# A change to a kernel

A Trainium2 kernel in Tile. Each change is traced through the code before it is run; then its result is given, and at the end why.

## The inputs

From the reference program:

~~~python
D_MODEL = 1024
BATCH = 1
SEQ = 1024
DEPTH = 2
DEC_BATCH = 1
DEC_SEQ = 32
PAST_LEN = 256
CHUNK = 64
N_A = DEPTH // 2
N_B = DEPTH - N_A
POOL_WINDOWS = (2, 4, 8, 16)
POOL_GROUP = D_MODEL // 8
POOL_WIDTH = 4 * POOL_GROUP
POOL_HIST = max(POOL_WINDOWS) - 1
N_DIFF_HEADS = 4
DIFF_HEAD_DIM = D_MODEL // 16
DIFF_V_DIM = 2 * DIFF_HEAD_DIM
DIFF_Q_WIDTH = N_DIFF_HEADS * 2 * DIFF_HEAD_DIM
DIFF_OUT_WIDTH = N_DIFF_HEADS * DIFF_V_DIM
N_MEM = 256
N_MEM_HEADS = 4
MEM_HEAD_DIM = D_MODEL // 8
MEM_WIDTH = N_MEM_HEADS * MEM_HEAD_DIM
MIX_IN = POOL_WIDTH + MEM_WIDTH
MIX_OUT = POOL_WIDTH + MEM_WIDTH
D_FF = 4 * D_MODEL
Q_BLOCK = 128
EPS = 1e-6
kernel_name = "yoco_pool_diffattn_streaming_step"
_drawn_inputs = setup_inputs
def setup_inputs(seed: int = 0) -> dict:
    key = jax.random.key(seed)
    ks = iter(jax.random.split(key, 32))
    f32 = jnp.float32
    nrm = lambda shape, s=1.0: jax.random.normal(next(ks), shape, f32) * s
    gain = lambda shape: 1.0 + 0.05 * jax.random.normal(next(ks), shape, f32)
    return {
        "x_prompt": nrm((BATCH, SEQ, D_MODEL)),
        "x_sample": nrm((DEC_BATCH, DEC_SEQ, D_MODEL)),
        "mem_prompt": nrm((BATCH, N_MEM, D_MODEL)),
        "cache_k": nrm((DEC_BATCH, PAST_LEN, N_DIFF_HEADS, DIFF_V_DIM)),
        "cache_v": nrm((DEC_BATCH, PAST_LEN, N_DIFF_HEADS, DIFF_V_DIM)),
        "cache_mem_k": nrm((DEPTH, DEC_BATCH, N_MEM, N_MEM_HEADS, MEM_HEAD_DIM)),
        "cache_mem_v": nrm((DEPTH, DEC_BATCH, N_MEM, N_MEM_HEADS, MEM_HEAD_DIM)),
        "state_pool": nrm((N_A, DEC_BATCH, POOL_HIST, POOL_WIDTH)),
        "g_attn": gain((DEPTH, D_MODEL)),
        "w_in": nrm((DEPTH, D_MODEL, MIX_IN), D_MODEL ** -0.5),
        "w_out": nrm((DEPTH, MIX_OUT, D_MODEL), MIX_OUT ** -0.5),
        "g_mem": gain((DEPTH, D_MODEL)),
        "w_mem_kv": nrm((DEPTH, D_MODEL, 2 * MEM_WIDTH), D_MODEL ** -0.5),
        "g_ffn": gain((DEPTH, D_MODEL)),
        "w_ff1": nrm((DEPTH, D_MODEL, D_FF), D_MODEL ** -0.5),
        "w_ff2": nrm((DEPTH, D_FF, D_MODEL), D_FF ** -0.5),
        "w_pool": nrm((N_A, 4, POOL_GROUP, POOL_GROUP), POOL_GROUP ** -0.5),
        "pool_scale": gain((N_A, POOL_WIDTH)),
        "lambda_qk": nrm((N_B, 4, DIFF_HEAD_DIM), 0.1),
        "g_subln": gain((N_B, DIFF_V_DIM)),
        "g_kv": gain((D_MODEL,)),
        "w_kv": nrm((D_MODEL, 2 * N_DIFF_HEADS * DIFF_V_DIM), D_MODEL ** -0.5),
        "g_final": gain((D_MODEL,)),
    }
def setup_inputs(seed=0):
    import zlib
    import numpy as np
    out = dict(_drawn_inputs(seed))
    spreads = {}
    factors = {'g_subln': 4.257}
    for name, (base, spread) in spreads.items():
        noise = np.random.default_rng([zlib.crc32(name.encode()), seed]).standard_normal(out[name].shape)
        drawn = base * np.exp(spread * noise) if base else spread * noise
        out[name] = __import__('jax').numpy.asarray(drawn.astype(out[name].dtype))
    for name, factor in factors.items():
        out[name] = (out[name] * factor).astype(out[name].dtype)
    return out
~~~

## The kernel

This version passes the check below. Parts that the changes do not touch are left out, as marked.

~~~python
import math
from contextlib import ExitStack
import numpy as np
import concourse.bass as bass
import concourse.tile as tile
from concourse import mybir
F32 = mybir.dt.float32
F32R = mybir.dt.float32r
AF = mybir.ActivationFunctionType
ALU = mybir.AluOpType
AX = mybir.AxisListType
D = 1024
SEQ = 1024
NS = 32
NT = SEQ + NS
GW = 352
NG = 3
C = 8
# ... lines 19 to 22 left out
SC_MEM = 128.0 ** -0.5
SC_DIFF = 64.0 ** -0.5
NB = 16
NW = 8
NRAW = 6
# ... lines 28 to 34 left out
class Kern:
    def __init__(self, ctx, tc, t):
        self.ctx, self.tc, self.nc, self.t = ctx, tc, tc.nc, t
    def mm3(self, ps, ah, al, bh, bl, first, last, more=False):
        mm = self.nc.tensor.matmul
        mm(ps, lhsT=ah, rhs=bh, start=first, stop=False, skip_group_check=more)
        mm(ps, lhsT=ah, rhs=bl, start=False, stop=False, skip_group_check=more)
        self.last_mm = mm(ps, lhsT=al, rhs=bh, start=False, stop=last, skip_group_check=more)
    def split(self, hi, lo, src, lo_eng=None):
        self.nc.scalar.copy(hi, src)
        (lo_eng or self.nc.vector).tensor_tensor(lo, src, hi.bitcast(F32), ALU.subtract)
# ... lines 46 to 70 left out
    def raw_tile(self, src):
        raw = self.wpool.tile([128, 4, 128], F32, tag="wraw", name="wraw", bufs=NRAW)
        self.nc.sync.dma_start(raw.rearrange("p a b -> p (a b)"), src)
        return raw
    def weight_load(self):
# ... lines 76 to 78 left out
        if w is None:
            self.wstop = True
        else:
            self.wraw.append(([self.raw_tile(w[0][:, 512 * a:512 * a + 512]) for a in range(2)],) + w[1:])
    def part(self, src, eng):
# ... lines 84 to 86 left out
        self.nc.scalar.copy(hi, src)
        eng.tensor_tensor(lo, src, hi.bitcast(F32), ALU.subtract)
        return hi, lo
    def weight_split(self):
        nc = self.nc
        if not self.wraw:
            self.weight_load()
        if not self.wraw:
            return
        raws, gcol, eng = self.wraw.pop(0)
        if gcol is not None:
            for a, raw in enumerate(raws):
                g = self.gains[:, gcol + 4 * a:gcol + 4 * a + 4].unsqueeze(2).broadcast_to([128, 4, 128])
                nc.gpsimd.tensor_tensor(raw, raw, g, ALU.mult)
        self.wready.append([self.part(raw, eng) for raw in raws])
    def weight(self):
        while len(self.wready) < 1 + self.ahead:
            n = len(self.wready)
            self.weight_split()
            if len(self.wready) == n:
                break
        return self.wready.pop(0)
    def dense(self, ps, W, g, turn=False):
        steps = self.g_dense(ps, W, g)
        with self.tc.issue_after(self.last_mm.ins) if turn else ExitStack():
            next(steps)
        for _ in steps:
            pass
    def g_dense(self, ps, W, g, chunks=range(C)):
        for c in chunks:
            hi, lo = W[c // 4]
            self.mm3(ps, hi[:, c % 4, :], lo[:, c % 4, :], self.xh[g][:, c, :], self.xl[g][:, c, :],
                     c == 0, c == C - 1)
            yield 0.45
# ... lines 121 to 132 stand in the diff
        return self.psum.tile([128, 512], F32, tag="dn", name="dn", bufs=2)
    def sctile(self):
        return self.psum.tile([128, 1024], F32, tag="sc", name="sc", bufs=2)
    def alloc_x(self, g):
        h = self.xpool.tile([128, C, GW], F32R, tag=f"xh{g}", name=f"xh{g}")
        l = self.xpool.tile([128, C, GW], F32R, tag=f"xl{g}", name=f"xl{g}")
        self.xh[g], self.xl[g] = h, l
    def after(self, tiles, fn):
        self.pend.append([tiles, fn])
    def tick(self):
        due = [x for x in self.pend if x[0] <= 1]
        self.pend = [[n - 1, fn] for n, fn in self.pend if n > 1]
        for _, fn in due:
            fn()
    def sumsq_add(self, acc, x, first, pool, N=GW, tag="sq", eng=None):
# ... lines 148 to 153 left out
        (eng or nc.vector).tensor_tensor(acc, acc, sq, ALU.add)
    def rstd(self, acc, n, r, pool=None, tile=None, out=False):
        nc = self.nc
        N = r.shape[-1]
        ps = (tile or self.stile)()[:, :N]
        acc = acc if isinstance(acc, list) else [acc]
        for i, part in enumerate(acc):
            nc.tensor.matmul(ps, lhsT=self.ones, rhs=part, start=i == 0, stop=i == len(acc) - 1)
        y = (pool or self.base).tile([128, N], F32, tag="rs_y", name="rs_y", bufs=1)
        nc.scalar.activation(y, ps, AF.Ln, bias=self.epsc, scale=1.0 / n)
        nc.scalar.activation(y, y, AF.Exp, scale=-0.5)
        nc.scalar.activation(r, y, AF.Square)
        nc.vector.scalar_tensor_tensor(r, ps, n * EPS, r, ALU.add, ALU.mult)
        nc.vector.tensor_scalar(r, r, -0.5 / n, 1.5, ALU.mult, ALU.add)
        nc.vector.tensor_tensor(ps if out else r, r, y, ALU.mult)
        return ps
    def new_rs(self, g):
        self.rs[g] = self.xpool.tile([128, GW], F32, tag=f"rs{g}", name=f"rs{g}")
        return self.rs[g]
    def take(self, x, g, c, gcol=None, pool=(1, 3, 5)):
        h, lo = self.xh[g][:, c, :], self.xl[g][:, c, :]
        if gcol is None:
            self.split(h, lo, x, self.nc.gpsimd if c in pool else self.nc.vector)
            return
        gain = self.gains[:, gcol + c:gcol + c + 1]
        self.nc.scalar.mul(h, x, gain)
        self.nc.vector.scalar_tensor_tensor(lo, x, gain, h.bitcast(F32), ALU.mult, ALU.subtract)
    def setup(self):
        nc, t, ctx, tc = self.nc, self.t, self.ctx, self.tc
        self.done = set()
        self.pu, self.pend, self.last_exp, self.last_add = {}, [], None, None
        self.wlist, self.wraw, self.wready, self.ahead, self.wstop = self.weights(), [], [], 1, False
        self.base = ctx.enter_context(tc.tile_pool(name="base", bufs=1))
        self.dram = ctx.enter_context(tc.tile_pool(name="dram", bufs=1, space=bass.MemoryType.DRAM))
        self.wpool = ctx.enter_context(tc.tile_pool(name="wpool", bufs=1))
        self.wdest = self.wpool, NW
        self.xpool = ctx.enter_context(tc.tile_pool(name="xpool", bufs=1))
        self.xh, self.xl, self.rs = [None] * NG, [None] * NG, [None] * NG
# ... lines 192 to 199 left out
        self.oscr = [[self.dram.tile([128, NT], F32, name=f"oscr{l}{c}") for c in range(8)] for l in range(2)]
# ... lines 201 to 209 left out
            dt = b.tile([128, 384], F32, tag="os", name="dt", bufs=2)
# ... lines 211 to 214 left out
        lq = b.tile([128, 388], F32, tag="os", name="lq", bufs=2)
# ... lines 216 to 228 left out
        self.mx = p.tile([128, C, 256], F32, name="memx", tag="memx")
        self.nc.sync.dma_start(self.mx, self.t["mem"])
    def mem_rstd(self, p):
        self.mr = p.tile([128, 256], F32, tag="mr", name="mr")
        acc = p.tile([128, 256], F32, tag="mks", name="macc", bufs=2)
# ... lines 234 to 237 left out
        for _ in self.mem_gains(l, p):
            pass
    def mem_gains(self, l, p):
        nc = self.nc
        self.mh = p.tile([128, C, 256], F32R, tag="mh", name="mh")
        self.ml = p.tile([128, C, 256], F32R, tag="ml", name="ml")
# ... lines 244 to 253 left out
    def mem_kv(self, l, j, p):
        nc, t = self.nc, self.t
        W = self.weight()
        ps = self.dntile()[:, :256]
# ... lines 258 to 262 left out
        s = p.tile([128, 256], F32, tag="mks", name="mks", bufs=2)
# ... lines 264 to 274 left out
        s2 = p.tile([128, 2, 128], F32, tag="mvs", name="mvs", bufs=2)
# ... lines 276 to 278 left out
    def mem_project(self, l, h, p, out, qs, gate=()):
        nc = self.nc
        W = self.weight()
        for key in gate:
            yield from self.until(key)
        q = [self.qp.tile([128, 2, 512], F32R, tag="q", name="mq", bufs=self.nq) for a in range(2)]
        for g in range(NG):
            ps = self.dntile()[:, :GW]
            yield from self.g_dense(ps, W, g)
            qf = p.tile([128, GW], F32, tag="qf", name="qf", bufs=2)
            nc.vector.tensor_tensor(qf, ps, self.rs[g], ALU.mult)
            for a, lo, hi in ((0, 0, 512), (1, 512, SEQ)):
                lo, hi = max(lo, g * GW), min(hi, (g + 1) * GW)
                if lo < hi:
                    s = slice(lo - 512 * a, hi - 512 * a)
                    self.split(q[a][:, 0, s], q[a][:, 1, s], qf[:, lo - g * GW:hi - g * GW], nc.gpsimd)
            if g == NG - 1:
                nc.gpsimd.tensor_copy(qs[:, h, :], qf[:, GW - NS:])
        out[h] = q
    def mem_load_kv(self, l, h, p):
# ... lines 299 to 303 left out
        self.split(k[:, 0], k[:, 1], kr)
        vr = p.tile([128, 2, 128], F32, tag="mkr", name="mvr", bufs=1)
        nc.sync.dma_start(vr, self.vscr[l][h])
        self.split(v[:, 0], v[:, 1], vr)
        return k, v
    def mem_scores(self, p, kv, q, key):
        nc = self.nc
        k = kv[0]
        sc = self.sctile()
        for i in range(4):
            qc = slice(128 * i, 128 * i + 128)
# ... lines 315 to 317 left out
        pr, rs = self.softmax(p, sc, 128, 4, 256, SC_MEM)
        for i in range(4):
            v4 = pr[:, 256 * i:256 * i + 256]
            (nc.gpsimd if i % 2 else nc.vector).tensor_scalar(v4, v4, rs[:, i:i + 1], 1.0, ALU.mult, ALU.mult)
        self.mem_pr = pr
        self.done.add(key)
        yield 0.33
    def mem_values(self, l, h, half, p, kv, pr):
# ... lines 326 to 328 left out
        for a in range(2):
            pt = self.mmtile()
# ... lines 331 to 333 left out
            ph = p.tile([128, 512], F32R, tag="aTh", name="aTh", bufs=2)
            pl = p.tile([128, 512], F32R, tag="aTl", name="aTl", bufs=2)
            self.split(ph, pl, pt)
            parts.append((ph, pl))
            yield 0.6
        po = self.mmtile()
# ... lines 340 to 348 stand in the diff
        vc = self.qp.tile([128, 4, 2, 128], F32, tag="q", name="mvc", bufs=self.nq)
        nc.scalar.dma_start(kc, t["cmk"][l])
# ... lines 351 to 356 stand in the diff
        nc.gpsimd.tensor_scalar(pr, pr, rs[:, 0:1], 1.0, ALU.mult, ALU.mult)
        yield from self.wait(4)
        pt = self.mmtile()[:, :256]
        for a in range(2):
            nc.tensor.transpose(pt[:, 128 * a:128 * a + 128], pr[:, 128 * a:128 * a + 128], self.ident)
        aT = p.tile([128, 256], F32, tag="aTh", name="msT", bufs=2)
        nc.scalar.copy(aT, pt)
        yield from self.wait(2)
        po = self.mmtile()[:, :128]
        for h in range(4):
            for a in range(2):
                b = 128 * a + NS * h
                nc.tensor.matmul(po[:, NS * h:NS * h + NS], lhsT=vc[:, h, a, :], rhs=aT[:, b:b + NS],
# ... lines 370 to 377 stand in the diff
            self.need(fill, qq, h)
            with self.tc.issue_after(self.last_exp.ins) if self.last_exp else ExitStack():
# ... lines 380 to 385 stand in the diff
                yield from self.mem_scores(p, kv, qq[h][half], ("m", l, h, half))
                self.later(3, self.mem_values(l, h, half, p, kv, self.mem_pr))
    def until(self, key):
        while key not in self.done:
            yield None
    def wait(self, w):
# ... lines 392 to 394 left out
    def drive(self, units, fill, ratio):
        self.queue, self.side, self.round = [], [], 0
        for unit in units:
            while self.step(unit, fill, ratio):
                pass
        idle = iter(())
        while self.queue or self.side:
            self.step(idle, fill, ratio)
    def step(self, unit, fill, ratio):
        w = next(unit, None)
        alive = w is not None
        owed = w or 0.0
        while self.queue and self.queue[0][0] <= self.round:
            t = next(self.queue[0][1], None)
            if t is None:
# ... lines 410 to 413 left out
        for x in list(self.side):
            t = next(x, None)
            if t is None:
# ... lines 417 to 421 left out
        while owed > 0:
            t = next(fill, -1.0)
            if t is None or t < 0:
# ... lines 425 to 427 left out
    def weave(self, main, other):
        for i, w in enumerate(main):
# ... lines 430 to 432 left out
        for _ in other:
            pass
# ... lines 435 to 437 left out
    def later(self, rounds, gen):
        self.queue.append((self.round + rounds, gen))
    def need(self, fill, where, k):
        while k not in where:
            t = next(fill, 0.0)
            assert t is not None or k in where
    def softmax(self, p, sc, P, n, W, scale, tag="pA3"):
# ... lines 445 to 455 left out
    def pool_tile(self, g):
        nc, t = self.nc, self.t
        U = self.qp.tile([128, 30 + SEQ + NS], F32, tag="q", name="U", bufs=self.nq)
        nc.gpsimd.memset(U[:, 0:15], 0.0)
        if g > 1:
            nc.sync.dma_start(U[:, 15 + SEQ:30 + SEQ], t["hist"][g])
        return U
    def pool_dense(self, W, U, gg):
        ps = self.dntile()[:, :GW]
# ... lines 465 to 472 left out
    def pool_project(self, g, p):
        W = self.weight()
        U = self.pool_tile(g)
# ... lines 476 to 478 left out
    def pool_diff(self, g, p, U, out):
# ... lines 480 to 500 left out
        nc.vector.tensor_tensor(df[:, 15:14 + w], e[:, :w - 1], U[:, 15:14 + w], ALU.subtract)
        dh = self.qp.tile([128, NT], F32R, tag="q", name="dh", bufs=self.nq)
        dl = self.qp.tile([128, NT], F32R, tag="q", name="dl", bufs=self.nq)
        out[g] = (dh, dl)
        for lo, hi in ((0, 512), (512, SEQ)):
            self.split(dh[:, lo:hi], dl[:, lo:hi], df[:, 15 + lo:15 + hi])
            yield
        self.split(dh[:, SEQ:], dl[:, SEQ:], df[:, 30 + SEQ:])
    def pool_out(self, g, p, d):
# ... lines 510 to 512 left out
        for gg in range(NG):
            s = slice(gg * GW, (gg + 1) * GW)
            ps = self.mmtile()[:, :GW]
            self.mm3(ps, self.wph[:, g, :], self.wpl[:, g, :], dh[:, s], dl[:, s], True, True)
            o = p.tile([128, GW], F32, tag="os", name="po", bufs=2)
            nc.scalar.mul(o, ps, sc)
            nc.sync.dma_start(self.oscr[0][g][:, s], o)
            yield 0.45
    def mix0(self, U, mp):
        nc, t = self.nc, self.t
        with self.tc.tile_pool(name="att0", bufs=1, reuse_waits="tile") as p:
            qs = p.tile([128, 4, NS], F32, name="mqs")
            self.claim(p, (("qf", GW, 2), ("st", 16, 4), ("pA3", 1024, 2), ("aTh", 512, 2), ("aTl", 512, 2),
                           ("mkr", 256, 1), ("mk", 512, 1), ("mv", 512, 1), ("os", 512, 2)))
            self.icnt = p.tile([128, 16], F32, name="icnt")
            nc.sync.dma_start(self.icnt, t["icnt"])
            dd, qq = {}, {}
            wr = p.tile([128, 4, 128], F32, tag="pA3", name="wpr", bufs=2)
            self.wph = mp.tile([128, 4, 128], F32R, tag="wph", name="wph")
            self.wpl = mp.tile([128, 4, 128], F32R, tag="wpl", name="wpl")
            nc.sync.dma_start(wr, t["w_pool"])
            self.split(self.wph, self.wpl, wr)
            self.mem_load(mp)
            self.mix0_drive(p, mp, dd, qq, qs, U)
    def claim(self, p, tags):
        for tag, n, bufs in tags:
            p.tile([128, n], F32, tag=tag, name=tag, bufs=bufs)
    def mix0_drive(self, p, mp, dd, qq, qs, U):
        fill = self.fill0(p, mp, dd, qq, qs, U)
        self.drive([self.mem_unit(0, p, fill, qq, self.mem_sample(0, p, qs))], fill, 1.9)
        for w in fill:
            assert w is not None
    def fill0(self, p, mp, dd, qq, qs, U):
        def kv(*js):
            for j in js:
                yield from self.mem_kv(0, j, mp)
        yield from self.weave(self.pool_project(2, p), self.pool_diff(0, p, U[0], dd))
        yield from self.pool_out(0, p, dd[0])
        yield from self.weave(self.pool_project(3, p), self.mem_parts(mp))
        yield from self.weave(kv(0, 1, 2), self.pool_diff(1, p, U[1], dd))
        yield from self.pool_out(1, p, dd[1])
        yield from self.weave(kv(3, 4, 5), self.pool_diff(2, p, self.pu[2], dd))
        yield from self.pool_out(2, p, dd[2])
        yield from self.weave(kv(6, 7), self.pool_diff(3, p, self.pu[3], dd))
        yield from self.mem_project(0, 0, p, qq, qs)
        yield from self.pool_out(3, p, dd[3])
        yield from self.mem_project(0, 1, p, qq, qs)
        self.mem_gain(1, mp)
        for j in range(4):
# ... lines 562 to 570 stand in the diff
        kst = self.pd.tile([128, NT], F32, tag="kst", name="kst", bufs=1)
        for g in ORDER if h == 0 else range(NG):
            ps = self.dntile()[:, :GW]
            yield from self.g_dense(ps, W, g)
            nc.vector.tensor_tensor(kst[:, g * GW:(g + 1) * GW], ps, self.rs[g], ALU.mult)
        nc.sync.dma_start(t["kT"][h], kst)
        W = self.weight()
        if h:
            yield from self.until(("v", h - 1))
        vst = self.pd.tile([128, NT], F32, tag="vst", name="vst", bufs=1)
        for g in range(NG):
            ps = self.dntile()[:, :GW]
            yield from self.g_dense(ps, W, g)
            nc.vector.tensor_tensor(vst[:, g * GW:(g + 1) * GW], ps, self.rs[g], ALU.mult)
        nc.sync.dma_start(t["vT"][h], vst)
        W = self.weight()
        Q = []
        for g in range(NG):
            ps = self.dntile()[:, :GW]
            yield from self.g_dense(ps, W, g)
            qf = p.tile([128, GW], F32, tag="qf", name="qf", bufs=2)
            nc.vector.tensor_tensor(qf, ps, self.rs[g], ALU.mult)
            lo, end = g * GW, min((g + 1) * GW, SEQ)
            if h:
                yield from self.until(("s", h - 1, (end - 1) // 256))
            while lo < end:
                n = lo // 256
                hi = min(end, 256 * (n + 1))
                s = slice(lo - 256 * n, hi - 256 * n)
                if len(Q) == n:
                    Q.append(self.qp.tile([128, 2, 2, 256], F32R, tag="q", name="Q", bufs=self.nq))
                q = Q[n]
                for c in range(2):
                    b = slice(64 * c, 64 * c + 64)
                    self.split(q[b, c, 0, s], q[b, c, 1, s], qf[b, lo - g * GW:hi - g * GW], nc.gpsimd)
                lo = hi
                if hi == 256 * (n + 1):
                    qd = q.bitcast(F32)
                    for c in range(2):
                        b, o = slice(64 * c, 64 * c + 64), slice(64 - 64 * c, 128 - 64 * c)
                        nc.sync.dma_start(qd[o, c], qd[b, c])
            if g == NG - 1:
                nc.gpsimd.tensor_copy(smp["q"][:, h, :], qf[:, GW - NS:])
        out[h] = {"vst": vst, "kst": kst, "Q": Q}
    def diff_keys(self, h, d, p, smp):
# ... lines 616 to 619 left out
        for a in range(4):
            s = slice(256 * a, 256 * a + 256)
            nc.scalar.copy(KS[0:64, 0, s], kst[0:64, s])
            nc.scalar.copy(KS[64:128, 1, s], kst[64:128, s])
# ... lines 624 to 690 left out
    def diff_values(self, h, pair, p, d, A):
# ... lines 692 to 694 left out
        po = None
        for kk in range(0, nk + 2, 2):
            if kk:
                if po is None:
                    po = self.mmtile()[:, :256]
# ... lines 700 to 729 left out
    def diff_sample(self, p, smp):
# ... lines 731 to 745 left out
        nc.vector.tensor_tensor(sb.rearrange("p (a b) -> p a b", a=2),
                                sc.rearrange("p (a b) -> p a b", a=2)[:, :, :288],
                                self.dists.unsqueeze(1).broadcast_to([128, 2, 288]), ALU.add)
        pr, rs = self.softmax(self.pd, sb, 128, 2, 288, SC_DIFF, "pA2")
        nc.vector.tensor_scalar(rs[:, 1:2], rs[:, 1:2], self.lam, None, ALU.mult)
        self.combine(p, 128, 288, pr[:, 0:288], pr[:, 288:576], rs[:, 0:1], rs[:, 1:2])
        yield from self.wait(5)
        pt = self.mmtile()
        for a in range(2):
            nc.tensor.transpose(pt[:, 128 * a:128 * a + 128], pr[:, 128 * a:128 * a + 128], self.ident)
        nc.tensor.transpose(pt[:NS, 256:384], pr[:, 256:288], self.ident)
        aT = p.tile([128, 384], F32, tag="aTh", name="dsT", bufs=2)
        nc.scalar.copy(aT[:, :256], pt[:, :256])
        nc.scalar.copy(aT[:NS, 256:], pt[:NS, 256:384])
        yield from self.wait(2)
        po = self.mmtile()[:, :128]
        for h in range(4):
            o = po[:, NS * h:NS * h + NS]
            for a in range(2):
                b = 128 * a + NS * h
                nc.tensor.matmul(o, lhsT=vc[:, h, a, :], rhs=aT[:, b:b + NS], start=a == 0, stop=False)
            nc.tensor.matmul(o, lhsT=smp["v"][:, h, :], rhs=aT[:NS, 256 + NS * h:256 + NS * h + NS],
                             start=False, stop=True)
        of = p.tile([128, 128], F32, tag="of", name="ofs", bufs=2)
        nc.scalar.copy(of, po)
        yield 0.6
        def store(o):
            for h in range(4):
                nc.sync.dma_start(self.oscr[1][h][:, SEQ:], o[:, NS * h:NS * h + NS])
        yield from self.subln(p, of, 128, store)
    def diff_unit(self, p, fill, dd, smp):
        for h in range(4):
            self.need(fill, dd, h)
# ... lines 779 to 783 left out
            for pair in range(4):
                A = []
                yield from self.backlog(2)
                yield from self.diff_scores(h, pair, p, d, A)
                self.later(3, self.diff_values(h, pair, p, d, A))
        self.side.append(self.diff_sample(p, smp))
    def mix1(self):
        self.nq, self.nmk = 4, 1
        with self.tc.tile_pool(name="attd", bufs=1, reuse_waits="tile") as self.pd, \
                self.tc.tile_pool(name="att1", bufs=1, reuse_waits="tile") as p:
            dd, qq = {}, {}
            self.qp = p
            self.claim(self.pd, (("kst", NT, 1), ("vst", NT, 1), ("ks", 2 * SEQ, 1), ("v", 2 * SEQ, 1), ("pA2", 768, 2),
                                 ("std", 8, 4), ("pad", 672, 1)))
            self.claim(p, (("q", 1024, self.nq), ("qf", GW, 2), ("st", 16, 4), ("pA3", 1024, 2), ("aTh", 512, 2),
                           ("aTl", 512, 2), ("mkr", 256, 1), ("mk", 512, 1), ("pad", 128, 1)))
            self.setup_late(p)
            self.claim(p, (("mv", 512, 1), ("p1", 1024, 1), ("rs_y", 256, 1), ("rs_r", 256, 1), ("sq", 256, 1),
                           ("of", 256, 2)))
            smp = {"q": p.tile([128, 4, NS], F32, name="qsd"), "k": p.tile([128, 4, NS], F32, name="ksd"),
                   "v": p.tile([NS, 4, 128], F32, name="vsd")}
            qs = p.tile([128, 4, NS], F32, name="mqs")
            fill = self.fill1(p, dd, qq, smp, qs)
            self.drive([self.diff_unit(p, fill, dd, smp), self.mem_unit(1, p, fill, qq, self.mem_sample(1, p, qs))], fill, 0.8)
    def fill1(self, p, dd, qq, smp, qs):
        for h in range(4):
            yield from self.diff_project(h, p, dd, smp)
# ... lines 811 to 830 stand in the diff
            for g in range(NG):
                nc.sync.dma_start(x[g][:, 0:3], xin[g][:, 0:3])
            for g in range(NG):
                nc.sync.dma_start(x[g][:, 3:8], xin[g][:, 3:8])
            with self.tc.tile_pool(name=f"out{l}", bufs=1, reuse_waits="tile") as po:
                self.claim(po, (("whi", 512, 2), ("wlo", 512, 2), ("xf", 4 * GW, 4)))
                self.project(l, sp, p, po, x, acc)
            with self.tc.tile_pool(name=f"h2{l}", bufs=1, reuse_waits="tile") as ph:
                self.claim(ph, (("ws", 512, 3),) + tuple((k, GW, 1) for k in ("b11", "b12", "b21", "b22", "g1")))
                self.ff(l, sp, p, ph, x, acc)
    def sum_tile(self, p, g):
        pool = p if g < 2 else self.xpool
# ... lines 843 to 851 stand in the diff
        def added(g, j, ps):
# ... lines 853 to 866 stand in the diff
            W[j] = self.weight()
        for g in range(2):
            for j in range(3, 8):
                ps = self.bank()
                self.dense(ps, W[j], g, True)
                added(g, j, ps)
            if g == 0:
                self.after(1, lambda: self.operands0(l, sp, po, x[0], acc[0]))
        more = self.operands1(l, sp, p, po, x[1], acc[1])
        for n, j in enumerate((3, 4, 5, 6, 7, 0, 1, 2)):
            ps = self.bank()
            self.dense(ps, W[j], 2, True)
            added(2, j, ps)
            if n < 3:
                self.wdest = self.wpool, NW
                W[n] = self.weight()
            if n:
                next(more, None)
        for _ in more:
            pass
        self.ahead = 1
        self.weight_load()
    def norm(self, l, g, x, c, out):
        k = GF + 8 * l + c
        self.nc.vector.scalar_tensor_tensor(out, x[:, c, :], self.gains[:, k:k + 1], self.rs[g], ALU.mult, ALU.mult)
        return out
    def operand(self, name, pool, tag):
        self.X[name] = pool.tile([128, 2, 4, GW], F32R, tag=tag, name=name)
    def put(self, name, s, src, pool=False):
        self.split(self.X[name][:, 0, s, :], self.X[name][:, 1, s, :], src[:, s, :], self.nc.gpsimd if pool else None)
    def normed(self, l, g, x, half, po):
        out = po.tile([128, 4, GW], F32, tag="xf", name="xf", bufs=4)
        for c in range(0, 4, 2):
            for i in (c, c + 1):
# ... lines 901 to 907 stand in the diff
            for out, s in self.normed(l, 0, x, half, po):
                self.put(name, s, out)
            self.x0.append(out)
    def operands1(self, l, sp, p, po, x, acc):
        def sub(out, a, b):
            for s in (slice(0, 2), slice(2, 4)):
# ... lines 914 to 920 stand in the diff
        for b22, s in self.normed(l, 1, x, 1, po):
            self.put("B22", s, b22)
        yield
        for b12, s in self.normed(l, 1, x, 0, po):
            pass
        for name, out, a, b in (("T1", b11, b12, b11), ("T3", b12, b22, b12), ("T2", b22, b22, b11),
                                ("T4", b21, b21, b22)):
            yield
# ... lines 929 to 935 stand in the diff
            xg = self.norm(l, 2, x, c, ph.tile([128, GW], F32, tag="h2h", name="xf", bufs=5))
            self.split(self.xh[2][:, c, :], self.xl[2][:, c, :], xg, self.nc.gpsimd if c % 2 else None)
            yield
    def ff(self, l, sp, p, ph, x, acc):
        self.l, self.p, self.ph = l, p, ph
        self.at, self.jobs = 0, []
        self.wdest = self.wpool, NW
# ... lines 943 to 951 left out
        self.plan_last(sp)
        self.jobs.sort(key=lambda x: x[0])
        while self.jobs[0][0] < 0:
            self.jobs.pop(0)[1]()
        self.D = [self.dntile()[:, :GW] for _ in range(2)]
        third = self.operands2(l, ph, x[2], acc[2])
        for _ in self.ff1_first():
# ... lines 959 to 962 left out
        for b in range(1, NB):
            for _ in self.ff1(b):
# ... lines 965 to 967 left out
        for _ in second:
            pass
# ... lines 970 to 976 left out
    def job(self, at, fn):
        self.jobs.append((at, fn))
# ... lines 979 to 986 left out
    def plan_weights(self, kind, b, at, loads, sums, parts):
# ... lines 988 to 991 left out
        def add(k):
            S[k] = S[2] if k == 4 else self.ph.tile([128, 4, 128], F32, tag="ws", name="ws", bufs=3)
            x, y, op = ((2, 3, ALU.add), (1, 0, ALU.subtract), (0, 2, ALU.subtract), (1, 2, ALU.subtract))[k - 1]
            x = S[1] if k == 2 else raw(x)
            y = S[2] if k == 4 else raw(y)
            nc.vector.tensor_tensor(S[k], x, y, op)
# ... lines 998 to 1015 left out
        pool, tag, bufs = {"p1": (self.xpool, "rs0", 1), "u2": (self.xpool, "rs1", 1), "G2": (self.xpool, "rs2", 1),
                           "T4": (self.xpool, "acc2", 1), "u3": (self.p, "acc0", 1), "T1": (self.p, "acc1", 1),
                           "T2": (self.p, "sq", 2), "T3": (self.p, "sq", 2),
                           "G1": (self.ph, "g1", 1) if b % 2 else (self.base, "rs_y", 1)}.get(
            k, (self.ph, k.lower(), 1))
# ... lines 1021 to 1026 left out
    def steps(self, ps, b, a, x, first=True, last=True, more=False):
# ... lines 1028 to 1036 left out
        yield from self.steps(ps, b, a, x, first=False, more=True)
# ... lines 1038 to 1041 left out
    def copy(self, k, ps):
        out = self.role(k)
        self.nc.scalar.copy(out, ps)
        return out
# ... lines 1046 to 1049 left out
    def ff1(self, b):
# ... lines 1051 to 1053 left out
        p1 = self.copy("p1", u)
        yield from self.plain(z, b, 1)
        yield from self.onto(u, b, "S2", "T2")
        u2 = self.copy("u2", u)
# ... lines 1058 to 1060 left out
        u3 = self.copy("u3", u)
# ... lines 1062 to 1068 left out
    def ff1_first(self):
        u, z = self.D
        m = [self.mmtile()[:, :GW] for _ in range(2)]
        self.H[0] = {}
        yield from self.steps(u, 0, "A11", "B11")
        p1 = self.copy("p1", u)
# ... lines 1075 to 1078 left out
        u2 = self.copy("u2", u)
        yield from self.steps(m[1], 0, "S4", "B22")
        b12 = self.role("B12")
        self.nc.vector.tensor_tensor(b12, u2, m[1], ALU.add)
        yield from self.onto(u, 0, "S3", "T3")
        u3 = self.copy("u3", u)
        self.nc.vector.tensor_tensor(b12, b12, z, ALU.add)
# ... lines 1086 to 1091 left out
    def hidden_part(self, b, k, place=None):
        if place is None:
# ... lines 1094 to 1098 left out
        self.split(hi, lo, self.H[b][k], self.nc.gpsimd)
# ... lines 1100 to 1104 left out
            self.nc.gpsimd.tensor_tensor(h[out], h[a], h[c], ALU.subtract)
        for k, o in (("B11", -7), ("G1", -3), ("G2", -2), ("B22", 4), ("B21", 5), ("T2", 9), ("T1", 13), ("T3", 14),
                     ("T4", 33)):
            self.job(at + o, lambda k=k: self.hidden_part(b, k))
        for o, out, a, c in ((-27, "T1", "B12", "B11"), (-25, "T2", "B22", "T1"), (-23, "T3", "B22", "B12"),
                             (2, "T4", "B21", "T2")):
            self.job(at + o, lambda out=out, a=a, c=c: sub(out, a, c))
# ... lines 1112 to 1118 stand in the diff
        def product(ps, a, k, j, first=True, last=True, more=False):
            hi, lo = self.A["r", b, a]
            self.mm3(ps, hi[:, j, :], lo[:, j, :], *H[k, "p"], first, last, more)
        def chain(a, k, j, g, u, first=False):
            product(X[j], a, k, j, first, True, not first)
            yield
            add(g, j, u, X[j])
        def plain(u, a1, a2, j):
            ps = self.mmtile()[:, :GW]
# ... lines 1128 to 1131 left out
            add(2, j, u, ps)
# ... lines 1133 to 1136 left out
        for j in range(4):
            ps = self.mmtile()[:, :GW]
            product(ps, "A12", "B21", j)
            yield
            add(0, j, 0, ps)
# ... lines 1142 to 1144 left out
        for n, j in ((1, 0), (0, 0), (1, 1), (0, 1), (2, 0), (0, 2), (2, 1), (1, 2), (0, 3), (1, 3), (2, 2), (2, 3)):
# ... lines 1146 to 1148 left out
            if n == 1:
                Y[j] = self.mmtile()[:, :GW]
# ... lines 1151 to 1154 left out
            add(1, j, 2 - n, Y[j])
# ... lines 1156 to 1159 left out
    def plan_last(self, sp):
        place = []
        def late(k):
            n = len(place) % 4
            t = sp.tile([128, 4, 2, GW], F32R, tag=f"s{len(place) // 4}", name="h2") if n == 0 else place[-1]
            place.append(t)
# ... lines 1166 to 1182 left out
        acc = [self.sum_tile(p, g) for g in range(NG)]
# ... lines 1184 to 1230 left out
        acc = p.tile([128, GW], F32, tag="acc", name=f"acc{g}", bufs=3)
# ... lines 1232 to 1234 left out
    def warm(self, p, n):
        w = p.tile([128, 512], F32R, name="warm")
        self.nc.vector.memset(w.bitcast(F32), 1.0)
        ps = self.sctile()[:, 512:]
        for _ in range(n):
            self.nc.tensor.matmul(ps, lhsT=w[:, :128], rhs=w, start=True, stop=True)
    def start(self, U):
        nc, t, tc = self.nc, self.t, self.tc
        with tc.tile_pool(name="pre", bufs=1, reuse_waits="tile") as pre:
            x = [pre.tile([128, C, GW], F32, name=f"x{g}") for g in reversed(range(NG))][::-1]
            W = [[], []]
            raws = []
            src = next(self.wlist)[0]
            for a in range(2):
                raw = self.wpool.tile([128, 4, 128], F32, tag="wraw", name="wraw", bufs=NRAW)
                nc.scalar.dma_start(raw.rearrange("p a b -> p (a b)"), src[:, 512 * a:512 * a + 512])
                raws.append(raw)
# ... lines 1252 to 1259 left out
            for g in range(2):
                nc.sync.dma_start(U[g][:, 15 + SEQ:30 + SEQ], t["hist"][g])
# ... lines 1262 to 1264 left out
            self.alloc_x(0)
            for a in range(2):
                W[0].append(self.part(raws[a], nc.vector))
                for c in range(4 * a, 4 * a + 4):
                    self.take(x[0][:, c, :], 0, c, GA)
            self.weight_split()
            W[1] = self.wready.pop(0)
            banks = [[self.dntile(), self.mmtile()] for _ in range(2)]
            sc = self.sctile()
            banks.append([sc[:, :512], sc[:, 512:]])
            acc = []
            for g in range(NG):
                if g:
                    self.alloc_x(g)
                    for c in range(C):
                        self.take(x[g][:, c, :], g, c, GA)
                for k in range(2):
                    for _ in self.g_dense(banks[g][k][:, :GW], W[k], g):
                        pass
                    if g == NG - 1:
                        self.factors(acc, k, banks, U)
                acc.append(self.x_sums(g, x[g], pre))
            self.factors(acc, 2, banks, U)
    def factors(self, acc, g, banks, U):
        with self.tc.issue_after(self.last_mm.ins):
            self.rstd(acc[g], D, self.new_rs(g))
        for k in range(2):
            self.pool_take(banks[g][k], U[k], g)
# ... lines 1293 to 1311 stand in the diff
    pidx = np.arange(128)[:, None]
    y = np.arange(1152)[None, :] - YOFF
    dtab = -np.abs(pidx - y).astype(np.float32)
    vis = (y // 64) <= (pidx // 64)
    dtab = np.where(vis, dtab, np.float32(-2.0 ** 100)).astype(np.float32)
    dists = -np.abs(PAST + np.arange(NS)[:, None] - np.arange(PAST + NS)[None, :]).astype(np.float32)
    dists = np.concatenate([dists * np.float32(8.0 * s) for s in SLOPES])
# ... lines 1319 to 1323 left out
def _tokens(xp, xs):
    x = np.concatenate([xp[0], xs[0]], axis=0)
    return x.reshape(NG, GW, C, 128).transpose(0, 3, 2, 1)
def _cols(*vs):
    return np.concatenate([np.asarray(v).reshape(-1, 128).T for v in vs], axis=1)
def kernel(**inputs):
# ... lines 1330 to 1334 left out
    arr["mem"] = a["mem_prompt"][0].reshape(256, C, 128).transpose(2, 1, 0)
# ... lines 1336 to 1342 left out
    arr["w_ff2"] = a["w_ff2"].reshape(64, 128, D)
# ... lines 1344 to 1349 left out
    outs = {"y": (NG, 128, C, GW), "mem_k": (2, 4, 128, 256), "mem_v": (2, 4, 128, 2, 128),
# ... lines 1351 to 1363 left out
    y = o["y"].transpose(0, 3, 2, 1).reshape(NT, D)
# ... lines 1365 to 1373 left out
~~~

## The check

Each version is built for the chip and then run in the instruction-level simulator with its race detector on. The run must end, and the outputs must be finite and agree with the reference within bounds. A version can fail by a data race, a semaphore race, a deadlock, NaN or inf, wrong values, a read of memory that it has not written, or a refusal by the build. The simulator fills memory that was never written with NaN and refuses most reads of bytes that still belong to an earlier tile. Tile gives a tile its slot at its first write; tiles of one tag take their slots in the order in which the code first writes them, while other ready work may be reordered; a deadlock over slots is found when the kernel is built.

## Change 1, to the kernel above

~~~diff
--- before.py
+++ after.py
@@ -121,12 +121,10 @@
         if chunks[-1] == C - 1:
             self.tick()
     def stile(self):
-        return self.xtile() if self.xbanks else self.sctile()[:, :512]
-    def xtile(self):
-        return self.psum.tile([128, 512], F32, tag="xb", name="xb", bufs=4)
-    def banks(self, name, xbanks):
-        self.xbanks = xbanks
-        return self.tc.tile_pool(name=name, bufs=1, space=bass.MemoryType.PSUM, reuse_waits="tile")
+        return self.sctile()[:, :512]
+    def xtiles(self):
+        pairs = [self.sctile() for _ in range(2)]
+        return [t[:, 512 * i:512 * i + 512] for t in pairs for i in range(2)]
     def mmtile(self):
         return self.psum.tile([128, 512], F32, tag="mm", name="mm", bufs=2)
     def dntile(self):
@@ -340,9 +338,17 @@
         for a in range(2):
             self.mm3(po, v[:, 0, a], v[:, 1, a], parts[a][0], parts[a][1], a == 0, a == 1)
             yield 0.65
-        o = p.tile([128, 512], F32, tag="os", name="mo", bufs=2)
-        nc.scalar.copy(o, po)
-        nc.sync.dma_start(self.oscr[l][4 + h][:, 512 * half:512 * half + 512], o)
+        if h < 3:
+            o = p.tile([128, 512], F32, tag="os", name="mo", bufs=2)
+            nc.scalar.copy(o, po)
+            nc.sync.dma_start(self.oscr[l][4 + h][:, 512 * half:512 * half + 512], o)
+            self.done.add(("o", l, h, half))
+            return
+        for g in range(NG):
+            a, b = max(512 * half, g * GW), min(512 * half + 512, (g + 1) * GW)
+            if a < b:
+                s = slice(a - g * GW, b - g * GW)
+                self.split(self.xh[g][:, C - 1, s], self.xl[g][:, C - 1, s], po[:, a - 512 * half:b - 512 * half])
     def mem_sample(self, l, p, qs):
         nc, t = self.nc, self.t
         kc = self.qp.tile([128, 4, 256], F32, tag="q", name="mkc", bufs=self.nq)
@@ -351,6 +357,7 @@
         nc.scalar.dma_start(vc, t["cmv"][l])
         yield from self.wait(3)
         sc = self.stile()
+        self.done.add(("m", l, "s"))
         for h in range(4):
             nc.tensor.matmul(sc[NS * h:NS * h + NS, :256], lhsT=qs[:, h, :], rhs=kc[:, h, :], start=True, stop=True)
         pr, rs = self.softmax(p, sc, 128, 1, 256, SC_MEM)
@@ -370,8 +377,11 @@
                                  start=a == 0, stop=a == 1)
         o = p.tile([128, 4, NS], F32, tag="os", name="oss", bufs=2)
         nc.scalar.copy(o.rearrange("p a b -> p (a b)"), po)
-        for h in range(4):
+        for h in range(3):
             nc.sync.dma_start(self.oscr[l][4 + h][:, SEQ:], o[:, h, :])
+        s = slice(GW - NS, GW)
+        self.split(self.xh[2][:, C - 1, s], self.xl[2][:, C - 1, s], o[:, 3, :])
+        self.done.add(("o", l, "s"))
         yield 0.6
     def mem_unit(self, l, p, fill, qq, sample):
         for h in range(4):
@@ -380,6 +390,7 @@
                 kv = self.mem_load_kv(l, h, p)
             self.last_exp = None
             if h == 3:
+                self.need(fill, self.done, ("x", l))
                 self.side.append(sample)
             for half in range(2):
                 yield from self.backlog(2)
@@ -562,9 +573,11 @@
             yield from self.mem_kv(1, j, mp)
         yield from self.mem_project(0, 2, p, qq, qs)
         yield from self.mem_project(0, 3, p, qq, qs, [("m", 0, 0, 1)])
+        self.new_x(0)
         for j in range(4, 8):
             yield from self.mem_kv(1, j, mp)
         self.tick()
+        yield from self.open_tiles(0)
     def diff_project(self, h, p, out, smp):
         nc, t = self.nc, self.t
         W = self.weight()
@@ -811,20 +824,41 @@
         gates = [[("s", 3, 1)], [("s", 3, 3)], [("m", 1, 0, 1)], [("m", 1, 1, 1)]]
         for h in range(4):
             yield from self.mem_project(1, h, p, qq, qs, gates[h])
+        self.new_x(1)
+        yield from self.open_tiles(1)
+    def new_x(self, l):
+        for g in range(NG):
+            self.alloc_x(g)
+        self.done.add(("x", l))
+    def open_tiles(self, l):
+        W = self.W = {}
+        self.open = []
+        for c in range(C - 1):
+            if c > 3:
+                for key in (("o", l, c - 4, 0), ("o", l, c - 4, 1), ("o", l, "s")):
+                    yield from self.until(key)
+            self.head(l, c)
+            if c < 3:
+                W[c] = self.weight()
+        places = [(0, 0), (0, 1), (0, 2), (1, 0), (1, 1), (1, 2)]
+        for n, (g, j) in enumerate(places):
+            if n == 2:
+                yield from self.until(("m", l, 3, 1))
+                X = self.xtiles()
+            ps = (self.dntile() if n < 2 else X[n - 2])[:, :GW]
+            self.open.append((g, j, ps))
+            yield from self.g_dense(ps, W[j], g, range(C - 1))
+    def head(self, l, c):
+        for g in range(NG):
+            o = self.wpool.tile([128, 512], F32, tag="wraw", name="o", bufs=NRAW)[:, :GW]
+            self.nc.sync.dma_start(o, self.oscr[l][c][:, g * GW:(g + 1) * GW])
+            self.take(o, g, c)
     def tail(self, l):
         nc, t = self.nc, self.t
         xin = t["xT"] if l == 0 else self.xscr
         with self.tc.tile_pool(name=f"s{l}", bufs=1, reuse_waits="tile") as sp, \
                 self.tc.tile_pool(name=f"ff{l}", bufs=1, reuse_waits="tile") as p:
-            o = [sp.tile([128, C, GW], F32, tag=f"s{g}", name=f"o{g}") for g in range(NG)]
-            for cs in (range(7), range(7, 8)):
-                for g in range(NG):
-                    for c in cs:
-                        nc.sync.dma_start(o[g][:, c, :], self.oscr[l][c][:, g * GW:(g + 1) * GW])
-            for g in range(NG):
-                self.alloc_x(g)
-                for c in range(C):
-                    self.take(o[g][:, c, :], g, c)
+            self.claim(sp, tuple((f"s{g}", C * GW, 1) for g in range(NG)))
             x = [p.tile([128, C, GW], F32, name=f"x{g}") for g in range(NG)]
             acc = [self.sum_tile(p, g) for g in range(NG)]
             self.claim(p, (("sq", GW, 2),))
@@ -843,9 +877,11 @@
         return pool.tile([128, GW], F32, tag=f"acc{g}", name=f"acc{g}")
     def bank(self):
         self.turn += 1
-        if self.turn < 8:
-            return (self.xtile if self.turn < 4 else self.dntile if self.turn < 6 else self.mmtile)()[:, :GW]
-        return (self.dntile, self.dntile, self.mmtile, self.mmtile)[self.turn % 4]()[:, :GW]
+        return (self.mmtile, self.mmtile, self.dntile, self.dntile)[self.turn % 4]()[:, :GW]
+    def factor(self, g):
+        if g == 0:
+            self.pair = self.sctile()
+        return self.pair[:, 512:] if g == 1 else (self.pair if g == 0 else self.sctile())[:, :512]
     def project(self, l, sp, p, po, x, acc):
         nc = self.nc
         self.turn = -1
@@ -853,14 +889,11 @@
             nc.vector.tensor_tensor(x[g][:, j, :], x[g][:, j, :], ps, ALU.add)
             self.sumsq_add(acc[g], x[g][:, j, :], j == first[g], p, eng=nc.gpsimd if g < 1 else None)
         first = (0, 0, 3)
-        W = {j: self.weight() for j in range(3)}
-        open_ = [(g, j, self.bank()) for g in range(2) for j in range(3)]
-        for cs in (range(7), range(7, 8)):
-            for g, j, ps in open_:
-                for _ in self.g_dense(ps, W[j], g, cs):
-                    pass
-                if cs[-1] == 7:
-                    added(g, j, ps)
+        W = self.W
+        for g, j, ps in self.open:
+            for _ in self.g_dense(ps, W[j], g, range(C - 1, C)):
+                pass
+            added(g, j, ps)
         self.ahead = 0
         for j in range(3, 8):
             self.wdest = (po, 2) if j == 7 else (self.wpool, NW)
@@ -901,7 +934,7 @@
                 self.norm(l, g, x, 4 * half + i, out[:, i, :])
             yield out, slice(c, c + 2)
     def operands0(self, l, sp, po, x, acc):
-        self.rs[0] = self.rstd(acc, D, self.new_rs(0), out=True)
+        self.rs[0] = self.rstd(acc, D, self.new_rs(0), tile=lambda: self.factor(0), out=True)
         self.X, self.x0 = {}, []
         for half, name in enumerate(("B11", "B21")):
             self.operand(name, sp, f"s{half}")
@@ -914,7 +947,7 @@
                 self.nc.vector.tensor_tensor(out[:, s], a[:, s], b[:, s], ALU.subtract)
                 yield s
         b11, b21 = self.x0
-        self.rs[1] = self.rstd(acc, D, self.new_rs(1), out=True)
+        self.rs[1] = self.rstd(acc, D, self.new_rs(1), tile=lambda: self.factor(1), out=True)
         self.operand("B22", sp, "s2")
         for name, tag in (("T1", "xh0"), ("T2", "xl0"), ("T3", "xh1"), ("T4", "xl1")):
             self.operand(name, self.xpool, tag)
@@ -929,7 +962,7 @@
             for s in sub(out, a, b):
                 self.put(name, s, out)
     def operands2(self, l, ph, x, acc):
-        self.rs[2] = self.rstd(acc, D, self.new_rs(2), out=True)
+        self.rs[2] = self.rstd(acc, D, self.new_rs(2), tile=lambda: self.factor(2), out=True)
         yield
         self.alloc_x(2)
         for c in range(C):
@@ -1112,7 +1145,7 @@
     def ff2_pair(self, b, x):
         nc = self.nc
         H = self.H[b]
-        X = [self.xtile()[:, :GW] for _ in range(4)]
+        X = [t[:, :GW] for t in self.xtiles()]
         def add(g, j, u, ps):
             xj = x[g][:, j + 4 * u, :]
             nc.vector.tensor_tensor(xj, xj, ps, ALU.add)
@@ -1293,19 +1326,16 @@
     def run(self):
         self.setup()
         self.nq, self.nmk = 6, 1
-        with self.tc.tile_pool(name="mem", bufs=1, reuse_waits="tile") as mp:
-            self.claim(mp, (("wph", 512, 1), ("wpl", 512, 1), ("memx", 2048, 1), ("mh", 2048, 1), ("ml", 2048, 1),
-                            ("mr", 256, 1), ("mks", 256, 2), ("mvs", 256, 2)))
-            with self.tc.tile_pool(name="mq0", bufs=1, reuse_waits="tile") as self.qp:
-                U = [self.pool_tile(g) for g in range(2)]
-                with self.banks("ps0", False) as self.psum:
+        with self.tc.tile_pool(name="ps", bufs=1, space=bass.MemoryType.PSUM, reuse_waits="tile") as self.psum:
+            with self.tc.tile_pool(name="mem", bufs=1, reuse_waits="tile") as mp:
+                self.claim(mp, (("wph", 512, 1), ("wpl", 512, 1), ("memx", 2048, 1), ("mh", 2048, 1), ("ml", 2048, 1),
+                                ("mr", 256, 1), ("mks", 256, 2), ("mvs", 256, 2)))
+                with self.tc.tile_pool(name="mq0", bufs=1, reuse_waits="tile") as self.qp:
+                    U = [self.pool_tile(g) for g in range(2)]
                     self.start(U)
                     self.mix0(U, mp)
-        with self.banks("ps1", True) as self.psum:
             self.tail(0)
-        with self.banks("ps2", False) as self.psum:
             self.mix1()
-        with self.banks("ps3", True) as self.psum:
             self.tail(1)
 def _tables():
     ident = np.eye(128, dtype=np.float32)
~~~

### Trace

1. The hunks, in order.
   - `stile`, `xtile` and `banks`: tag "xb" goes. `xtiles` takes two "sc" tiles and cuts each into two 512-column halves.
   - `mem_values`: for h = 3 the output goes straight into chunk 7 of `xh`/`xl`. For h < 3, `done` gets ("o", l, h, half).
   - `mem_sample`: head 3 is split into `xh[2]`/`xl[2]` chunk 7, and `done` gets ("m", l, "s") and ("o", l, "s").
   - `mem_unit`: `need(fill, self.done, ("x", l))` before the sample is appended.
   - `fill0` and `fill1`: `new_x` is added after the last `mem_project`, and `open_tiles` at the end. `head` uses tag "wraw".
   - `tail`: loads and takes go, `claim(sp, ...)` comes.
   - `bank`, `factor`, `project`: PSUM rotation, and the open tiles now come from `self.open`.
   - `operands0/1/2` pass `tile=`; `ff2_pair` uses `xtiles`; `run` has one PSUM pool.

2. PSUM space. Tags in "ps": "mm" 2 × 512 fp32 = 2 banks, "dn" 2 banks, "sc" 2 × 1024 fp32 = 4 banks. That is 8 of 8 banks, and no other printed tag uses this pool. The sum fits exactly.

3. Do the halves of an "sc" tile put two engines in one bank? `t[:, 512 * i:512 * i + 512]` is 2 KiB, one whole bank. In `ff2_pair`, X[0] may be read by VectorE while TensorE writes X[1]. The Trainium skill's PSUM page says different banks do not collide, and `first_mm` clears only the bank of its output. That closes it.

4. `factor`: g = 0 takes a new "sc" tile, g = 1 uses its second bank, g = 2 takes the other slot. The open X tiles are closed by `added` before `operands0` is called through `after`, so both slots come free. `ff2_pair` asks for both later, after `normed` and `operands2` have read rs[0..2]. No cycle over "sc" appears there.

5. `bank` rotation: turns 0 and 1 give "mm", 2 and 3 "dn". The "dn" tiles of the open places (0,0) and (0,1) are finished by the loop over `self.open`, ahead of the first `bank()`. This order is safe.

6. New `xh` while the old one is read? In `fill0` the last dense on the old tiles is `mem_project(0, 3)`; `mem_kv` has its own `mh`/`ml`. In `fill1` it is `mem_project(1, 3)`. `new_x` follows both. The sample and `mem_values` for h = 3 come after `need(fill, self.done, ("x", l))`, so they write the new tiles.

7. Weight order. `W[c] = self.weight()` for c = 0..2 follows `mem_kv(1, 7)` or `mem_project(1, 3)`, and `project` goes on with j = 3, the old sequence. Slots: 6 for W[0..2] plus 2 ahead make NW = 8, as before. "wraw" tiles of `head` are read at once by `take`.

8. Can `head(1, 0..3)` read `oscr[1]` before `diff_sample` has stored into `[:, SEQ:]`? No gate is printed; the order rests on `mem_project(1, 3)` waiting for ("m", 1, 1, 1) and on round counts. The sample's lines are partly left out. This stays a possible fault, not a shown one.

9. Who runs `open_tiles` to its end? For l = 0 `mix0_drive` has, after `self.drive(...)`, `for w in fill: assert w is not None`, which drains it. For l = 1 the last line of `mix1` is `self.drive([self.diff_unit(...), self.mem_unit(...)], fill, 0.8)`, with nothing after it, and no hunk touches `mix1`.
   Formerly `fill1` ended with `mem_project(1, 3)`, which `need(fill, qq, h)` forces to its end. Now generator work lies behind it.
   Does `drive` drain? Its end is `while self.queue or self.side: self.step(idle, fill, ratio)`, and `step` takes from `fill` only `while owed > 0`. It stops with queue and side, not with `fill`.

10. Count the work left at l = 1. Six places × 7 chunks = 42 yields of 0.45 = 18.9. The last four places (28 yields, 12.6) wait for ("m", 1, 3, 1), the last scores.
    After those scores, what is owed comes from 0.33, from two `mem_values` of about 0.6 + 0.6 + 0.65 + 0.65 = 2.5 each, and from the sample's remainder: about 6 or 7. Whether ratio 0.8 multiplies or divides (those lines are left out), that buys about 5 to 9, short of 12.6.

11. The earlier gate makes it worse. For c = 4, `until(("o", l, "s"))` holds the heads until `mem_sample` ends. That generator is appended only at h = 3 and passes `wait(3)`, `wait(4)` and `wait(2)`, running beside the last scores and values. While it is unfinished, `until` yields None and `step` breaks off its loop or skips on. So most of the owed rounds at h = 3 buy nothing, and when the sample ends, only the last value rounds remain.
    Once queue and side are empty, `drive` returns and the generator is dropped.

12. Consequence in `tail(1)`. `for g, j, ps in self.open` handles only the places appended.
    - If the generator stops within the first three places, (1, 0) is missing. `first = (0, 0, 3)` makes j = 0 the initialising call for acc[1]; the first call that comes is j = 3 with `first` false, and `tensor_tensor(acc, acc, sq, ALU.add)` reads acc[1] bytes that nothing wrote.
    - If it stops at the c = 4..6 gates, `dense(ps, W[3], 0)` reads chunks of `xh[0]` without a take, in a slot of an earlier tile.
    - If it reaches place (1, 0) or beyond, a place lacks chunks or (1, 1), (1, 2) are never added: finite but wrong.

13. Remaining places. `self.W` is filled at c < 3, before any gate of c > 3, so `W[j]` exists. The asserts in `need` pass, because keys "x" and `qq[3]` are set before the first None. `mem_values` for h = 3 reads PSUM on ScalarE and VectorE, both legal; `split` there uses the default VectorE. `claim(sp, ...)` gives C·GW, the size of `operand` tiles.

14. Weighing. The missing drain of `fill` in `mix1` is met on every schedule, since emission is decided in Python. With the stall of step 11, the stop most likely falls before place (1, 0), so a read of unwritten or stale bytes in `tail(1)` is forecast first. Wrong values are the second candidate, and the ungated `head(1, 0..3)` a further, weaker source of unwritten reads. The doubt lies in the lines of `step` left out.

Verdict before the run: it reads memory that it has not written, or goes out of bounds (chance of passing: 23 in 100).

### Result

The version read memory that it had not written, or went out of bounds.

~~~text
RuntimeError: Attempt to read data for sbuf tensor acc1_15738 (id: 2288) accessed memory that's potentially conflicting with
  - mvr_15448 (line 303, 
~~~

## Trying a fix

Steps 9 and 12 found this fault. The message, cut after line 303, names acc1_15738, the tile `sum_tile` makes for g = 1. Its conflict is mvr_15448, the `mvr` of `mem_load_kv`. The repair must run `fill1` to its end before `tail(1)`, while its pools are open.

~~~diff
--- before.py
+++ after.py
@@ -819,4 +819,6 @@
             fill = self.fill1(p, dd, qq, smp, qs)
             self.drive([self.diff_unit(p, fill, dd, smp), self.mem_unit(1, p, fill, qq, self.mem_sample(1, p, qs))], fill, 0.8)
+            for w in fill:
+                assert w is not None
     def fill1(self, p, dd, qq, smp, qs):
         for h in range(4):
~~~

After `drive`, queue and side are empty, so the score, value and sample keys are set and the drain never meets None. All six places then get seven chunks, and the call for (1, 0) initialises acc[1]. PSUM and weight slots stay as counted. The main risk is step 8: `head(1, 0..3)` has no gate against the stores of `diff_sample`, although several rounds of memory scores likely precede it. Chance of passing: 80 in 100.

The patched version passed the check.

The run confirms that driving `fill1` to its end lets the version pass; the patched version was not run on a chip. The patch cures the fault and adds no wait. It takes back no line of the change: places that `drive` does not reach are only emitted behind the attention work. That `head(1, 0..3)` follows the stores of `diff_sample` was guessed over left-out lines; a gate there would fix that order in the code, and this run did not need one.

## Why change 1 failed

The rule that decides comes from the check: most reads of an earlier tile's bytes are refused until the new tile has written them, and the `tensor_tensor` on acc[1] is such a read. Before the change no product lay behind `mem_project(1, 3)` in `fill1`, and `project` made its own open places, so a filler left at that point lost nothing.

A chip would be harmed too, by the code: the group's sum of squares would start from leftover bytes, and the missing places' products would never reach `x` (not run).

The trace in hindsight. The forecast was right, and steps 9 and 12 decided it. The recount holds: 42 × 0.45 = 18.9, 28 × 0.45 = 12.6, and about 2.5 for one `mem_values` from its printed yields. Steps 10 and 11 estimate the stopping point over left-out lines of `step`, `wait` and `mem_values`; the message supports a stop after place (0, 0) was appended and before (1, 0). Step 12's alternatives, a stop at the gates or beyond (1, 0), were likely not met. Step 8's ungated `head(1, 0..3)` did not show as a fault: the patched version passed without a gate there, which shows the order for the emission that was run and supplies no rule for it.

To carry over. When work that a later stage needs is put at the end of a filler generator, check at each place that drives it that something drains it to the end, and which accumulator's initialising call is lost if it stops early.
